# Reordered half-products for output column blocks 2 and 3 in the last chunk of each MLP, with per-block PSUM accumulators and moved transpose slots

A Trainium2 kernel in Tile, reviewed for correctness before it was run.

## The reference

~~~python
import jax, jax.numpy as jnp
from jax import lax
import numpy as np
D_MODEL = 2048
BATCH = 1
SEQ = 256
DEPTH = 2
CONV_DIM = D_MODEL // 2
CONV_WIDTH = 31
NSA_HEADS = 16
NSA_HEAD_DIM = 64
NSA_KV_HEADS = 4
NSA_GROUP = NSA_HEADS // NSA_KV_HEADS
N_BRANCH = 3
CMP_LEN = 32
CMP_STRIDE = 16
CMP_HIDDEN = 2 * NSA_HEAD_DIM
SEL_LEN = 64
SEL_TOPK = 16
WINDOW = 512
Q_BLOCK = 128
FORCE_BONUS = 1e3
NEG_INF = -1e30
POOL_WINDOWS = (2, 4, 8, 16)
POOL_GROUPS = len(POOL_WINDOWS)
POOL_DIM = D_MODEL // POOL_GROUPS
D_FF = 4 * D_MODEL
EPS = 1e-6
Q_COLS = NSA_HEADS * NSA_HEAD_DIM
KV_COLS = NSA_KV_HEADS * NSA_HEAD_DIM
GATE_COLS = NSA_HEADS * N_BRANCH
IN_COLS = 2 * CONV_DIM + Q_COLS + 2 * N_BRANCH * KV_COLS + GATE_COLS
N_EVEN = (DEPTH + 1) // 2
N_ODD = DEPTH // 2
kernel_name = "hybrid_conv_nsa_pool_block"
def rmsnorm(x, g):
    xf = x.astype(jnp.float32)
    r = lax.rsqrt(jnp.mean(xf * xf, axis=-1, keepdims=True) + EPS)
    return (xf * r * g.astype(jnp.float32)).astype(x.dtype)
def layernorm(x, g, b):
    xf = x.astype(jnp.float32)
    mu = jnp.mean(xf, axis=-1, keepdims=True)
    xc = xf - mu
    var = jnp.mean(xc * xc, axis=-1, keepdims=True)
    y = xc * lax.rsqrt(var + EPS) * g.astype(jnp.float32) + b.astype(jnp.float32)
    return y.astype(x.dtype)
def masked_softmax(s, mask):
    s = jnp.where(mask, s.astype(jnp.float32), NEG_INF)
    p = jax.nn.softmax(s, axis=-1)
    return jnp.where(mask, p, 0.0)
def causal_depthwise_conv(u, w, b):
    C = u.shape[-1]
    lhs = jnp.pad(u, ((0, 0), (CONV_WIDTH - 1, 0), (0, 0)))
    out = lax.conv_general_dilated(
        lhs, w[:, None, :].astype(u.dtype), window_strides=(1,), padding='VALID',
        dimension_numbers=('NWC', 'WIO', 'NWC'), feature_group_count=C)
    return out + b
def compress_blocks(k, pos, w1, w2):
    B, S, G, dh = k.shape
    ch = k.reshape(B, S // CMP_STRIDE, CMP_STRIDE, G, dh)
    blk = jnp.concatenate([ch[:, :-1], ch[:, 1:]], axis=2)
    blk = blk + pos[None, None, :, None, :]
    nc = blk.shape[1]
    blk = blk.transpose(0, 1, 3, 2, 4).reshape(B, nc, G, CMP_LEN * dh)
    h = jax.nn.silu(blk @ w1)
    return h @ w2
def nsa(q, k_c, v_c, k_s, v_s, k_w, v_w, gates, pos_k, pos_v, kw1, kw2, vw1, vw2):
    B, S, H, dh = q.shape
    G, R = NSA_KV_HEADS, NSA_GROUP
    scale = dh ** -0.5
    q = q.reshape(B, S, G, R, dh)
    gates = gates.reshape(B, S, G, R, N_BRANCH)
    kc = compress_blocks(k_c, pos_k, kw1, kw2)
    vc = compress_blocks(v_c, pos_v, vw1, vw2)
    nc = kc.shape[1]
    cmp_start = jnp.arange(nc) * CMP_STRIDE
    cmp_end = cmp_start + CMP_LEN - 1
    n_sel = S // SEL_LEN
    topk = min(SEL_TOPK, n_sel)
    sel_start = jnp.arange(n_sel) * SEL_LEN
    overlap = ((cmp_start[:, None] <= sel_start[None, :] + SEL_LEN - 1)
               & (cmp_end[:, None] >= sel_start[None, :])).astype(jnp.float32)
    ks_blk = k_s.reshape(B, n_sel, SEL_LEN, G, dh).transpose(0, 3, 1, 2, 4)
    vs_blk = v_s.reshape(B, n_sel, SEL_LEN, G, dh).transpose(0, 3, 1, 2, 4)
    gather = jax.vmap(jax.vmap(lambda blk, i: blk[i]))
    kw_pad = jnp.pad(k_w, ((0, 0), (WINDOW, 0), (0, 0), (0, 0)))
    vw_pad = jnp.pad(v_w, ((0, 0), (WINDOW, 0), (0, 0), (0, 0)))
    sel_j = jnp.arange(n_sel)
    sel_off = jnp.arange(SEL_LEN)
    win_off = jnp.arange(WINDOW + Q_BLOCK)
    def block_fn(bi):
        s0 = bi * Q_BLOCK
        qb = lax.dynamic_slice_in_dim(q, s0, Q_BLOCK, axis=1)
        gb = lax.dynamic_slice_in_dim(gates, s0, Q_BLOCK, axis=1)
        t = s0 + jnp.arange(Q_BLOCK)
        sc = jnp.einsum('bqgrd,bngd->bgrqn', qb, kc) * scale
        pc = masked_softmax(sc, cmp_end[None, :] <= t[:, None])
        oc = jnp.einsum('bgrqn,bngd->bqgrd', pc.astype(vc.dtype), vc)
        imp = jnp.einsum('bgrqn,nj->bgqj', pc, overlap)
        cur = t // SEL_LEN
        forced = (sel_j[None, :] == 0) | (sel_j[None, :] == cur[:, None]) | (sel_j[None, :] == cur[:, None] - 1)
        future = sel_j[None, :] > cur[:, None]
        imp = jnp.where(future, NEG_INF, imp + jnp.where(forced, FORCE_BONUS, 0.0))
        _, idx = lax.top_k(imp, topk)
        ks_sel = gather(ks_blk, idx)
        vs_sel = gather(vs_blk, idx)
        ss = jnp.einsum('bqgrd,bgqkld->bgrqkl', qb, ks_sel) * scale
        kpos = idx[..., None] * SEL_LEN + sel_off
        ms = (kpos <= t[:, None, None])[:, :, None]
        ps = masked_softmax(ss.reshape(B, G, R, Q_BLOCK, topk * SEL_LEN),
                            ms.reshape(B, G, 1, Q_BLOCK, topk * SEL_LEN))
        ps = ps.reshape(B, G, R, Q_BLOCK, topk, SEL_LEN).astype(vs_sel.dtype)
        os_ = jnp.einsum('bgrqkl,bgqkld->bqgrd', ps, vs_sel)
        kwb = lax.dynamic_slice_in_dim(kw_pad, s0, WINDOW + Q_BLOCK, axis=1)
        vwb = lax.dynamic_slice_in_dim(vw_pad, s0, WINDOW + Q_BLOCK, axis=1)
        wpos = s0 - WINDOW + win_off
        mw = ((wpos[None, :] <= t[:, None]) & (wpos[None, :] > t[:, None] - WINDOW)
              & (wpos[None, :] >= 0))
        sw = jnp.einsum('bqgrd,bkgd->bgrqk', qb, kwb) * scale
        pw = masked_softmax(sw, mw).astype(vwb.dtype)
        ow = jnp.einsum('bgrqk,bkgd->bqgrd', pw, vwb)
        return gb[..., 0:1] * oc + gb[..., 1:2] * os_ + gb[..., 2:3] * ow
    out = lax.map(block_fn, jnp.arange(S // Q_BLOCK))
    out = out.transpose(1, 0, 2, 3, 4, 5).reshape(B, S, H * dh)
    return out
def even_mixer(x, g, w_in, w_out, conv_w, conv_b, ln_g, ln_b,
               pos_k, pos_v, kw1, kw2, vw1, vw2):
    B, S, _ = x.shape
    xn = rmsnorm(x, g)
    proj = xn @ w_in
    sizes = [CONV_DIM, CONV_DIM, Q_COLS] + [KV_COLS] * (2 * N_BRANCH) + [GATE_COLS]
    cuts = list(np.cumsum(sizes)[:-1])
    a, gt, q, k_c, v_c, k_s, v_s, k_w, v_w, gl = jnp.split(proj, cuts, axis=-1)
    c = a * jax.nn.sigmoid(gt)
    c = causal_depthwise_conv(c, conv_w, conv_b)
    c = jax.nn.silu(layernorm(c, ln_g, ln_b))
    kv = lambda t_: t_.reshape(B, S, NSA_KV_HEADS, NSA_HEAD_DIM)
    o = nsa(q.reshape(B, S, NSA_HEADS, NSA_HEAD_DIM), kv(k_c), kv(v_c), kv(k_s), kv(v_s),
            kv(k_w), kv(v_w), jax.nn.sigmoid(gl.reshape(B, S, NSA_HEADS, N_BRANCH)),
            pos_k, pos_v, kw1, kw2, vw1, vw2)
    return jnp.concatenate([c, o], axis=-1) @ w_out
def odd_mixer(x, g, pool_w, pool_scale):
    B, S, _ = x.shape
    xn = rmsnorm(x, g).astype(jnp.float32)
    cs = jnp.cumsum(xn, axis=1)
    pos1 = jnp.arange(1, S + 1)
    parts = []
    for gi, w in enumerate(POOL_WINDOWS):
        sl = slice(gi * POOL_DIM, (gi + 1) * POOL_DIM)
        csg = cs[..., sl]
        shifted = jnp.pad(csg, ((0, 0), (w, 0), (0, 0)))[:, :S]
        cnt = jnp.minimum(pos1, w).astype(jnp.float32)
        parts.append((csg - shifted) / cnt[None, :, None] - xn[..., sl])
    p = jnp.stack(parts, axis=2).astype(x.dtype)
    y = jnp.einsum('bsgp,gpo->bsgo', p, pool_w).reshape(B, S, D_MODEL)
    return y * pool_scale
def mlp(x, g, w1, w2):
    h = rmsnorm(x, g) @ w1
    h = jnp.square(jax.nn.relu(h))
    return h @ w2
def setup_inputs(seed: int = 0) -> dict:
    key = jax.random.key(seed)
    ks = jax.random.split(key, 24)
    nrm = lambda k, shape, s: jax.random.normal(k, shape, jnp.float32) * s
    dh = NSA_HEAD_DIM
    return {
        "x": nrm(ks[0], (BATCH, SEQ, D_MODEL), 1.0),
        "mix_norm": 1.0 + nrm(ks[1], (DEPTH, D_MODEL), 0.02),
        "mlp_norm": 1.0 + nrm(ks[2], (DEPTH, D_MODEL), 0.02),
        "w_mlp_in": nrm(ks[3], (DEPTH, D_MODEL, D_FF), D_MODEL ** -0.5),
        "w_mlp_out": nrm(ks[4], (DEPTH, D_FF, D_MODEL), D_FF ** -0.5),
        "w_in": nrm(ks[5], (N_EVEN, D_MODEL, IN_COLS), D_MODEL ** -0.5),
        "w_out": nrm(ks[6], (N_EVEN, D_MODEL, D_MODEL), D_MODEL ** -0.5),
        "conv_w": nrm(ks[7], (N_EVEN, CONV_WIDTH, CONV_DIM), CONV_WIDTH ** -0.5),
        "conv_b": nrm(ks[8], (N_EVEN, CONV_DIM), 0.01),
        "conv_ln_g": 1.0 + nrm(ks[9], (N_EVEN, CONV_DIM), 0.02),
        "conv_ln_b": nrm(ks[10], (N_EVEN, CONV_DIM), 0.01),
        "cmp_pos_k": nrm(ks[11], (N_EVEN, CMP_LEN, dh), 0.1),
        "cmp_pos_v": nrm(ks[12], (N_EVEN, CMP_LEN, dh), 0.1),
        "cmp_k_w1": nrm(ks[13], (N_EVEN, CMP_LEN * dh, CMP_HIDDEN), (CMP_LEN * dh) ** -0.5),
        "cmp_k_w2": nrm(ks[14], (N_EVEN, CMP_HIDDEN, dh), CMP_HIDDEN ** -0.5),
        "cmp_v_w1": nrm(ks[15], (N_EVEN, CMP_LEN * dh, CMP_HIDDEN), (CMP_LEN * dh) ** -0.5),
        "cmp_v_w2": nrm(ks[16], (N_EVEN, CMP_HIDDEN, dh), CMP_HIDDEN ** -0.5),
        "pool_w": nrm(ks[17], (N_ODD, POOL_GROUPS, POOL_DIM, POOL_DIM), POOL_DIM ** -0.5),
        "pool_scale": 1.0 + nrm(ks[18], (N_ODD, D_MODEL), 0.02),
        "final_norm": 1.0 + nrm(ks[19], (D_MODEL,), 0.02),
    }
def reference(x, mix_norm, mlp_norm, w_mlp_in, w_mlp_out, w_in, w_out, conv_w, conv_b,
              conv_ln_g, conv_ln_b, cmp_pos_k, cmp_pos_v, cmp_k_w1, cmp_k_w2,
              cmp_v_w1, cmp_v_w2, pool_w, pool_scale, final_norm):
    for layer in range(DEPTH):
        i = layer // 2
        if layer % 2 == 0:
            x = x + even_mixer(x, mix_norm[layer], w_in[i], w_out[i], conv_w[i], conv_b[i],
                               conv_ln_g[i], conv_ln_b[i], cmp_pos_k[i], cmp_pos_v[i],
                               cmp_k_w1[i], cmp_k_w2[i], cmp_v_w1[i], cmp_v_w2[i])
        else:
            x = x + odd_mixer(x, mix_norm[layer], pool_w[i], pool_scale[i])
        x = x + mlp(x, mlp_norm[layer], w_mlp_in[layer], w_mlp_out[layer])
    return rmsnorm(x, final_norm)
_drawn_inputs = setup_inputs
def setup_inputs(seed=0):
    import zlib
    import numpy as np
    out = dict(_drawn_inputs(seed))
    spreads = {}
    factors = {'mix_norm': 3.814,
     'conv_b': 20.045,
     'conv_ln_g': 22.73,
     'conv_ln_b': 52.198,
     'cmp_pos_k': 8.0,
     'pool_scale': 17.466,
     'final_norm': 8.496,
     'mlp_norm': 7.187,
     'cmp_pos_v': 7.582}
    for name, (base, spread) in spreads.items():
        noise = np.random.default_rng([zlib.crc32(name.encode()), seed]).standard_normal(out[name].shape)
        drawn = base * np.exp(spread * noise) if base else spread * noise
        out[name] = __import__('jax').numpy.asarray(drawn.astype(out[name].dtype))
    for name, factor in factors.items():
        out[name] = (out[name] * factor).astype(out[name].dtype)
    return out
~~~

## The kernel before

This version passed the check below.

Parts that the change does not touch are left out, as marked.

~~~python
from contextlib import ExitStack
import numpy as np
import concourse.bass as bass
import concourse.tile as tile
from concourse import mybir
from concourse._compat import with_exitstack
F32 = mybir.dt.float32
F32R = mybir.dt.float32r
AF = mybir.ActivationFunctionType
ALU = mybir.AluOpType
AX = mybir.AxisListType.X
PSUM = bass.MemoryType.PSUM
P = 128
S = 256
D = 2048
FF = 8192
KT = D // P
CONV = 1024
CW = 31
HEADS = 16
DH = 64
NCMP = 15
EPS = 1e-6
NEG = -1e30
AHEAD_DMA = 2
AHEAD_SPLIT = 2
RAW_BUFS = 3
PLAIN = 4
WARM = 2
RHO, SLACK, CATCH_UP = 0.99, 1.0, 1.1
W_BUFS = 3
CHUNKS = 8
GROUPS = (2, 1, 3, 0)
MIX_UNITS = 52
LAST_TAP = (1, 0)
DENSE = 3
LN_FROM = 4
O_ORDER = ((0, 0), (1, 0), (0, 1), (1, 1), (2, 0), (2, 1), (3, 0), (3, 1))
V_MIX0, V_MIX1, V_MLP0, V_MLP1, V_CB, V_LNG, V_LNB, V_PK, V_PV, V_PS, V_GF = 0, 16, 32, 48, 64, 72, 80, 88, 104, 120, 136
POOL_W = (2, 4, 8, 16)
# ... lines 41 to 50 left out
class Weights:
# ... lines 52 to 58 left out
    def load(self, pieces=1):
# ... lines 60 to 62 left out
        if "z" in use:
            for tiles, name, bufs in ((self.z, "z", 2), (self.b, "b", 1)):
                t = tiles[use["set"]] = self.zpool.tile([P, D], F32, tag=name, bufs=bufs, name=name)
# ... lines 66 to 68 left out
        t = self.pool.tile([P, D], F32, tag="raw", bufs=RAW_BUFS, name="wraw")
# ... lines 70 to 90 left out
    def pieces(self):
        nc = self.nc
        while self.split < self.n:
            if self.split >= PLAIN:
                use = self.uses[self.split]
                raw = self.raw.pop(self.split) if "raw" in use else {"z": self.z, "b": self.b}[use["from"]][use["set"]]
                hi = self.pool.tile([P, D], F32R, tag="whi", bufs=W_BUFS, name="whi")
                lo = self.pool.tile([P, D], F32R, tag="wlo", bufs=W_BUFS, name="wlo")
# ... lines 99 to 128 left out
def trunk(ctx: ExitStack, tc: tile.TileContext, a: dict, out: bass.AP, dump: dict | None = None):
# ... lines 130 to 132 left out
    const = ctx.enter_context(tc.tile_pool(name="const", bufs=1, side="left"))
    wpool = ctx.enter_context(tc.tile_pool(name="wpool", bufs=1, side="left"))
    act = ctx.enter_context(tc.tile_pool(name="act", bufs=1, side="left"))
# ... lines 136 to 141 left out
    W = Weights(nc, vector, wpool, a["ws"], _uses())
    xraw = act.tile([P, KT, S], F32, tag="xr", bufs=1, name="xraw")
    vec = const.tile([P, a["vec"].shape[1]], F32, name="vec")
# ... lines 145 to 153 left out
    ident = const.tile([P, P], F32, name="ident")
    nc.scalar.dma_start(ident, a["ident"])
    identr = const.tile([P, P], F32R, name="identr")
    neg_half = const.tile([P, 2], F32, name="neg_half")
    vector.memset(neg_half, -0.5)
    nc.scalar.activation(const.tile([P, 2], F32, name="table"), neg_half, AF.Square)
    onesm = const.tile([P, P], F32, name="onesm")
    vector.memset(onesm, 1.0 / CONV)
    def rms(ss, scale=1.0 / D):
        ms = const.tile([P, 2], F32, tag="ms", bufs=2, name="ms")
        vector.tensor_scalar(ms, ss, scale, EPS, op0=ALU.mult, op1=ALU.add)
        r = const.tile([P, 2], F32, tag="r", bufs=2, name="r")
# ... lines 166 to 176 left out
    def turn_x(dc, g0, bank):
        xT[dc] = act.tile([P, 4, 512], F32R, tag="xT", bufs=4, name="xT")
        for h in range(2):
# ... lines 180 to 184 left out
            for f in range(2):
# ... lines 186 to 188 left out
                vector.scalar_tensor_tensor(o[:, 256:512], t[:, f], g, o[:, 0:256].bitcast(F32),
                                            op0=ALU.mult, op1=ALU.subtract)
    def by_token(acc, X, hi, lo, first, last, between=None, outer=False):
        order = [(k, tok) for k in range(4) for tok in range(2)]
        if outer:
            order.sort(key=lambda o: o[1])
        for n, (k, tok) in enumerate(order):
            xh, xl = (X[:, k, i * 256 + tok * P:i * 256 + (tok + 1) * P] for i in range(2))
            mm(acc[tok], xh, hi[:, k], start=(first and k == 0), stop=False)
            mm(acc[tok], xh, lo[:, k], start=False, stop=False)
            mm(acc[tok], xl, hi[:, k], start=False, stop=(last and k == 3))
            if between is not None and n % 2:
                between(n // 2)
    with ExitStack() as mx:
        mix = mx.enter_context(tc.tile_pool(name="mix", bufs=1, side="right", reuse_waits="tile"))
        ps1 = mx.enter_context(ExitStack())
        ps = ps1.enter_context(tc.tile_pool(name="ps1", bufs=1, space=PSUM, reuse_waits="tile"))
        def acc1(n=256, dt=F32):
            return ps.tile([P, 512], dt, tag="acc", bufs=8, name="acc")[:, 0:n]
        zeros = mix.tile([P, 512], F32, tag="p", bufs=3, name="zeros")
# ... lines 209 to 219 left out
        x32 = [mix.tile([P, 8, S], F32, tag="q8", bufs=2, name="x32") for _ in range(2)]
        sqt = mix.tile([P, 2, 4, S], F32, tag="e8", bufs=1, name="sq", padded_shape=[P, 2, 5, S])
# ... lines 222 to 233 left out
        r0 = const.tile([P, 2], F32, name="r0")
        rbc = mix.tile([P, S], F32, tag="row", bufs=4, name="rbc")
# ... lines 236 to 239 left out
        def split_x():
            lo = []
            for j in range(4):
# ... lines 243 to 245 left out
                t = act.tile([P, 4, 512], F32R, tag="xT", bufs=4, name="xT")
# ... lines 247 to 253 left out
        cw = const.tile([P, 8, CW], F32, name="cw")
# ... lines 255 to 272 left out
        def unit_cols(*accs):
            ws = [W.next(16) for _ in accs]
            for u in range(4):
                X = xT[u]
                for acc, w in zip(accs, ws):
                    for k in range(4):
                        kk_ = 4 * u + k
# ... lines 280 to 287 left out
                beside(u)
        def mm3_toks(acc, X, k, hi, lo, tok, first, last):
            xh, xl = X[:, k, tok * P:(tok + 1) * P], X[:, k, 256 + tok * P:256 + (tok + 1) * P]
            mm(acc, xh, hi, start=first, stop=False)
            mm(acc, xh, lo, start=False, stop=False)
            mm(acc, xl, hi, start=False, stop=last)
        csum = mix.tile([P, S], F32, name="csum")
        def conv_ops():
# ... lines 296 to 314 left out
        def glu(g, late_g, a, late_a, out):
            sg = mix.tile([P, 256], F32, tag="row", bufs=4, name="sg")
# ... lines 317 to 325 left out
        for ct in range(1, 8):
# ... lines 327 to 329 left out
            if ct == 1:
                ctile = act.tile([P, 8 * 286 + 8 * 256], F32, tag="xr", bufs=1, name="ctile")
# ... lines 332 to 339 left out
        for i in range(2):
            t = mix.tile([P, KT, P], F32, tag="q8", bufs=2, name="w1")
            nc.gpsimd.dma_start(t, a["cmp_w1"][i])
            w1.append(t)
        w2 = const.tile([P, 2, P], F32, name="w2")
        nc.gpsimd.dma_start(w2, a["cmp_w2"])
        wgl = []
        for i in range(2):
            t = mix.tile([P, 512], F32, tag="tt", bufs=3, name="wgl")[:, 0:384]
            nc.gpsimd.dma_start(t, a["wgl"][:, i * 384:(i + 1) * 384])
            wgl.append(t.rearrange("p (k f) -> p k f", k=8))
        kk = mix.tile([P, 2, 5, 256], F32, tag="e8", bufs=1, name="kk")
# ... lines 352 to 362 left out
        kk2 = mix.tile([P, 2, 2, 2, 256], F32R, name="kk2")
        klo = mix.tile([P, 2, 2, 2, 256], F32R, name="klo")
        v = mix.tile([P, 2, 2, 256], F32, name="v")
        def keys_values(br):
            for i in range(2):
                acc = acc1()
                unit_cols(acc)
                hi = mix.tile([P, 256], F32R, tag="row", bufs=4, name="khi")
# ... lines 371 to 375 left out
                for h in range(2):
                    for o in range(2):
                        nc.scalar.activation(kk2[64 * o:64 * o + 64, i, h, br], hi[64 * h:64 * h + 64].bitcast(F32), AF.Copy)
            accs = [acc1() for _ in range(2)]
            for u in range(2):
                hi, lo = W.next(8)
                for tok in range(2):
                    for k in range(8):
                        mm3_toks(accs[tok], xT[2 * u + k // 4], k % 4, hi[:, k], lo[:, k], tok,
                                 u == 0 and k == 0, u == 1 and k == 7)
                        if k % 4 == 3:
                            beside(2 * tok + k // 4)
            for tok in range(2):
                nc.scalar.activation(v[:, br, tok], accs[tok], AF.Copy)
        hid = mix.tile([P, 2, 4, 16], F32, name="hid")
        wg = [None]
        def hidden_steps(i):
# ... lines 393 to 398 left out
            def silu():
                pb = const.tile([P, 1], F32, tag="pb", bufs=2, name="pb")
                vector.tensor_copy(pb, pc[0][:, 60:61])
                hz = const.tile([P, 4, 15], F32, tag="hz", bufs=2, name="hz")
                vector.tensor_scalar(hz.rearrange("p g n -> p (g n)"), pc[0][:, 0:60], pb, None, op0=ALU.add)
                hs = const.tile([P, 4, 15], F32, tag="hs", bufs=2, name="hs")
# ... lines 405 to 408 left out
        def split_gates():
            w = mix.tile([P, KT, P], F32R, tag="q8", bufs=2, name="wg")
# ... lines 411 to 415 left out
        kcT = mix.tile([P, 2, 2, 2, 16], F32R, name="kcT")
        vb = mix.tile([P, 4, 4, 64], F32, name="vb")
# ... lines 418 to 426 left out
        hv = mix.tile([P, 4, 4, 32], F32, tag="p", bufs=3, name="hv")
# ... lines 428 to 446 left out
        gates = mix.tile([P, 2, HEADS, 3], F32, name="gates")
# ... lines 448 to 453 left out
        gT = mix.tile([P, 256], F32, tag="row", bufs=4, name="gT")
# ... lines 455 to 464 left out
        masks = const.tile([P, P + 33], F32, name="masks")
        nc.gpsimd.dma_start(masks, a["masks"])
        cmaskr = const.tile([P, P], F32R, name="cmaskr")
# ... lines 468 to 472 left out
        ps = ps2.enter_context(tc.tile_pool(name="ps2", bufs=1, space=PSUM, reuse_waits="tile"))
        o_tok = mix.tile([P, 2, 1024], F32, tag="e8", bufs=1, name="o_tok")
        qT, Pt, Tt, SM, PV, PC, PP, ab = {}, {}, {}, {}, {}, {}, {}, {}
        def bank(tag, dt=F32):
            return ps.tile([P, 512], dt, tag=tag, bufs=2, name=tag)
        def of_step(s):
            return s // 4, s // 2 % 2, 1 - s % 2
        def scores(s):
            j, half, tok = of_step(s)
            n = P * (tok + 1)
            S_ = bank("S")[:, 0:2 * n].rearrange("p (b k) -> p b k", b=2)
# ... lines 484 to 487 left out
            if s % 4 == 0:
                SM[j] = const.tile([P, 2, 2, 2], F32, tag="sums", bufs=4, name="sums")
            nb = const.tile([P, 2], F32, tag="nb", bufs=3, name="nb")
            p = mix.tile([P, 2, n], F32, tag="p", bufs=3, name="p", padded_shape=[P, 2, 256])
# ... lines 492 to 498 left out
        def transpose_p(s):
# ... lines 500 to 504 left out
            def evac():
                tt = mix.tile([P, n, P], F32, tag="tt", bufs=3, name="tt", padded_shape=[P, 4, P])
# ... lines 507 to 526 left out
        def combine(j):
            m, r = divmod(j, 4)
            w = const.tile([P, 2, 2, 2], F32, tag="w", bufs=2, name="w")
            vector.reciprocal(w, SM.pop(j))
            vector.tensor_mul(w, w, gates[:, :, 8 * m + r:8 * m + r + 5:4, 1:3])
            tmp = mix.tile([P, 2, 2, 2, 64], F32, tag="ln", bufs=3, name="cmb")
# ... lines 533 to 551 left out
        def cmp_scores(j):
# ... lines 553 to 559 left out
            if r == 0:
                PC[m] = mix.tile([P, 2, 2, 4, 16], F32, tag="row", bufs=4, name="scm")
            lo = const.tile([P, 2, 2, 16], F32, tag="sclo", bufs=2, name="sclo")
# ... lines 563 to 566 left out
        def cmp_max(m):
            PP[m] = mix.tile([P, 2, 2, 4, 32], F32, tag="ln", bufs=3, name="pp")
            nc.gpsimd.memset(PP[m], 0.0)
            cm = const.tile([P, 16], F32, tag="cm", bufs=2, name="cm")
# ... lines 571 to 576 left out
        def cmp_weigh(m):
            s3 = PC[m].rearrange("p t h r n -> p (t h r) n")
            sm = const.tile([P, 2, 2, 4], F32, tag="csm", bufs=2, name="csm")
# ... lines 580 to 590 left out
        def cmp_transpose(m):
# ... lines 592 to 597 left out
            pcT = mix.tile([P, 2, 2, P], F32, tag="ln", bufs=3, name="pcT")
# ... lines 599 to 611 left out
        def ln_mean():
# ... lines 613 to 615 left out
            ln["mean"] = mix.tile([P, 256], F32, tag="row", bufs=4, name="mean")
# ... lines 617 to 621 left out
        def ln_square(i):
            ln[i] = mix.tile([P, 2, 256], F32, tag="ln", bufs=3, name="sq")
# ... lines 624 to 636 left out
        def ln_rows():
            transposed()
            out = mix.tile([P, 256], F32, tag="row", bufs=4, name="rstd")
# ... lines 640 to 647 left out
        def ln_sigmoid(i):
            ln[i] = mix.tile([P, 2, 256], F32, tag="ln", bufs=3, name="lsg")
# ... lines 650 to 657 left out
        def y_part(i, h):
            if i % 2 == 0 and yc[i // 2] is None:
                yc[i // 2] = mix.tile([P, 4, 512], F32R, tag="q8", bufs=2, name="yc")
# ... lines 661 to 673 left out
        def o_transposed(m, b):
            if not yo:
                yo.extend(act.tile([P, 4, 512], F32R, tag="xT", bufs=4, name="yo") for _ in range(2))
# ... lines 677 to 686 left out
        for j in range(8):
# ... lines 688 to 690 left out
            qT[j] = mix.tile([P, 2, 256], F32R, tag="q", bufs=2, name="q")
# ... lines 692 to 723 left out
        def load_x(i, n, tag, bufs):
            t = (act if tag == "xT" else mix).tile([P, 2, n * 512], F32, tag=tag, bufs=bufs, name="xt",
                                                   padded_shape=[P, 2, 1024])
            nc.sync.dma_start(t, a["xn"][:, :, i * 512:(i + n) * 512])
            for q in range(n):
                xt[i + q] = t[:, :, q * 512:(q + 1) * 512]
        load_x(0, 2, "xT", 4)
        load_x(2, 1, "xT", 4)
        def o_half():
            if ln_steps and conv is None and len(steps) <= LN_FROM:
                ln_steps.pop(0)()
            for _ in range(2 if len(steps) > DENSE else 1):
                if steps:
                    steps.pop(0)()
            pump()
        def out_unit(acc, Y, u, between, done):
            hi, lo = W.next()
            def quarter(q):
                W.quarter(q)
                between()
            by_token(acc, Y, hi, lo, u == 0, u == 1, quarter, u == 1)
            if u == 1:
                done()
        accs = {}
        for dc, u in O_ORDER:
            if (dc, u) == (1, 0):
                while len(steps) > 4:
                    steps.pop(0)()
            if u == 0:
                accs[dc] = [bank("S" if dc % 2 else "acc") for _ in range(2)]
            if u == 1 and dc == 0:
                while steps:
                    steps.pop(0)()
                o_transposed(1, 0)
                o_transposed(1, 1)
                load_x(3, 1, "e8", 1)
            def add():
                for tok in range(2):
                    d = xt[dc][:, tok]
                    vector.tensor_add(d, d, accs[dc][tok])
            out_unit(accs[dc], yo[u], u, o_half, add)
            if (dc, u) == LAST_TAP:
                pump(all=True)
        while len(ln_steps) > 2:
            ln_steps.pop(0)()
        if "cacc" in dump:
            nc.sync.dma_start(dump["cacc"], cacc)
        if "o_tok" in dump:
            nc.sync.dma_start(dump["o_tok"], o_tok)
        ps2.close()
        ps = ctx.enter_context(tc.tile_pool(name="ps3", bufs=1, space=PSUM, reuse_waits="tile"))
        def bank3():
            return ps.tile([P, 512], F32, tag="acc", bufs=8, name="acc")
        x = act.tile([P, 2, D], F32, tag="xr", bufs=1, name="x")
        turns = []
        def beside_conv():
            if ln_steps:
                ln_steps.pop(0)()
            elif turns:
                turns.pop(0)()
        for dc, u in O_ORDER:
            if u == 0:
                accs[dc] = [bank3() for _ in range(2)]
            def finish():
                for tok in range(2):
                    vector.tensor_add(x[:, tok, dc * 512:(dc + 1) * 512], xt[dc][:, tok], accs[dc][tok])
                turns.extend([lambda: None, lambda dc=dc: turn_x(dc, V_MLP0, bank3)])
            out_unit(accs[dc], yc[u], u, beside_conv, finish)
        if "x1" in dump:
            nc.sync.dma_start(dump["x1"], x)
    W.lead, W.cut = 1, 2
    mlp = ctx.enter_context(tc.tile_pool(name="mlp", bufs=1, side="right", reuse_waits="tile"))
    def ssq_tile():
        return mlp.tile([P, 2, 4], F32, tag="ssq", bufs=2, name="ssq")
    def add_squares(tok, dc, ssq):
        j = mlp.tile([P, 512], mybir.dt.bfloat16, tag="sq", bufs=1, name="sq")
        nc.scalar.activation(j, x[:, tok, dc * 512:(dc + 1) * 512], AF.Square, accum_out=ssq[:, tok, dc:dc + 1])
    def token_ms(ssq):
        n = ssq.shape[1]
        ms = const.tile([P, 2], F32, tag="ms", bufs=2, name="ms")[:, 0:n]
        vector.tensor_reduce(ms, ssq, axis=AX, op=ALU.add)
        vector.tensor_scalar(ms, ms, 1.0 / D, EPS, op0=ALU.mult, op1=ALU.add)
        return ms
    def factor(ssq):
        n = ssq.shape[1]
        r = const.tile([P, 2], F32, tag="r", bufs=2, name="r")[:, 0:n]
        nc.gpsimd.tensor_tensor(r, token_ms(ssq), neg_half[:, 0:n], op=ALU.pow)
        return r
    def form(tag):
        if tag == "f21":
            return mlp.tile([P, 1024], F32R, tag="t", bufs=3, name=tag)
        return mlp.tile([P, 1024], F32R, tag=tag, bufs=1, name=tag)
    def hidden(acc, out):
        nc.scalar.activation(out, acc, AF.Relu)
        nc.scalar.activation(out, out, AF.Square)
    def unit_wide(acc):
        hi, lo = W.next(16)
        for k in range(16):
            Xh, Xl = (xT[k // 4][:, k % 4, i * 256:(i + 1) * 256] for i in range(2))
            mm(acc, hi[:, k], Xh, start=(k == 0), stop=False)
            mm(acc, hi[:, k], Xl, start=False, stop=False)
            mm(acc, lo[:, k], Xh, start=False, stop=(k == 15))
    def t_tile():
        return mlp.tile([P, 4, 256], F32, tag="t", bufs=3, name="t")
    def first_hidden(order, turns=()):
        accs = [bank3()[:, 0:256] for _ in range(4)]
        T[0, 0] = t_tile()
        for u in range(4):
            hi, lo = W.next()
            for ft in range(4):
                f = slice(ft * P, (ft + 1) * P)
                for k in range(4):
                    Xh, Xl = (xT[order[u]][:, k, i * 256:(i + 1) * 256] for i in range(2))
                    mm(accs[ft], hi[:, k, f], Xh, start=(u == 0 and k == 0), stop=False)
                    mm(accs[ft], hi[:, k, f], Xl, start=False, stop=False)
                    mm(accs[ft], lo[:, k, f], Xh, start=False, stop=(u == 3 and k == 3))
                if u == 3:
                    hidden(accs[ft], T[0, 0][:, ft])
                elif ft == 1 and turns:
                    turns.pop(0)()
            yield
    T, F, sums, pending = {}, {}, {}, []
    def quarter(c, tok, half):
        return T[c, half][:, :, tok * P:(tok + 1) * P]
    def make(tag, src):
        def rounded():
            F[tag] = form(tag).rearrange("p (k t) -> p k t", k=4)
            nc.scalar.activation(F[tag][:, :, 0:P], src(), AF.Copy)
        def rest():
            vector.tensor_sub(F[tag][:, :, P:2 * P], src(), F[tag][:, :, 0:P].bitcast(F32))
            pending.remove(tag)
        pending.append(tag)
        W.queue += [rounded, rest]
    def make_sum(c, tag):
        def add():
            s = sums[tag] = mlp.tile([P, 4, P], F32, tag="s", bufs=3, name="s")
            if tag == "s1":
                vector.tensor_sub(s, quarter(c, 1, 0), quarter(c, 1, 1))
            elif tag == "s2":
                vector.tensor_sub(s, sums["s1"], quarter(c, 0, 0))
            elif tag == "s3":
                vector.tensor_sub(s, quarter(c, 0, 0), quarter(c, 1, 0))
            else:
                vector.tensor_add(s, sums["s2"], quarter(c, 0, 1))
        W.queue.append(add)
        make(tag, lambda: sums[tag])
    def made(tag):
        while tag in pending:
            W.queue.pop(0)()
        return F[tag]
    def product(acc, tag, first):
        hi, lo = W.next()
        X = made(tag)
        for k in range(4):
            xh, xl = X[:, k, 0:P], X[:, k, P:2 * P]
            mm(acc, xh, hi[:, k], start=(first and k == 0), stop=False, skip_group_check=True)
            mm(acc, xh, lo[:, k], start=False, stop=False, skip_group_check=True)
            mm(acc, xl, hi[:, k], start=False, stop=(k == 3), skip_group_check=True)
    def run_mlp(after, first, at_last=lambda: None):
        ssq = ssq_tile()
        r2 = const.tile([P, 2], F32, tag="r2", bufs=2, name="r2")
        nr2 = const.tile([P, 2], F32, tag="nr2", bufs=2, name="nr2")
        def update(tok, dc, acc, r=r2):
            o = x[:, tok, dc * 512:(dc + 1) * 512]
            vector.scalar_tensor_tensor(o, acc, r[:, tok:tok + 1], o, op0=ALU.mult, op1=ALU.add)
        def tile_of(c, j):
            if j % 4 == 0:
                T[c, j // 4] = t_tile()
            acc = bank3()[:, 0:256]
            unit_wide(acc)
            hidden(acc, T[c, j // 4][:, j % 4])
        for _ in first():
            pass
        make("f11", lambda: quarter(0, 0, 0))
        make_sum(0, "s3")
        for j in range(4, 8):
            tile_of(0, j)
            for tok in range(2):
                add_squares(tok, j - 4, ssq)
        vector.reciprocal(r2, token_ms(ssq))
        vector.tensor_scalar(nr2, r2, -1.0, None, op0=ALU.mult)
        def second_half(c):
            make("f12", lambda: quarter(c, 0, 1))
            for tag in ("s1", "s2", "s4"):
                make_sum(c, tag)
        second_half(0)
        make("f22", lambda: quarter(0, 1, 1))
        later = []
        for c in range(CHUNKS):
            last = c == CHUNKS - 1
            for s in range(1 if last else 2):
                d0, d1 = 2 * s, 2 * s + 1
                A, C = bank3(), bank3()
                n, acc = [4 * s], []
                def done(tok, dc):
                    if last:
                        later.extend(after(tok, dc))
                def turn():
                    if last and later:
                        later.pop(0)()
                def g():
                    if last:
                        other(2 + n[0] // 2, n[0] % 2)
                    else:
                        tile_of(c + 1, n[0])
                    n[0] += 1
                def other(dc, half):
                    if half == 0:
                        acc[:] = [bank3() for _ in range(2)]
                    hi, lo = W.next()
                    X = [made(tag) for tag in (("f11", "f21"), ("f12", "f22"))[half]]
                    order = [(k, tok) for k in range(4) for tok in range(2)]
                    if half:
                        order.sort(key=lambda o: o[1])
                    for k, tok in order:
                        xh, xl = X[tok][:, k, 0:P], X[tok][:, k, P:2 * P]
                        mm(acc[tok], xh, hi[:, k], start=(half == 0 and k == 0), stop=False)
                        mm(acc[tok], xh, lo[:, k], start=False, stop=False)
                        mm(acc[tok], xl, hi[:, k], start=False, stop=(half == 1 and k == 3))
                        if half and k == 3:
                            update(tok, dc, acc[tok])
                            done(tok, dc)
                product(A, "f11", True)
                if last:
                    at_last()
                update(0, d0, A)
                if s:
                    make("f11", lambda c=c: quarter(c + 1, 0, 0))
                g()
                B = bank3()
                product(B, "f12", True)
                update(0, d0, B)
                done(0, d0)
                product(C, "s1", True)
                update(1, d1, C)
                if c == CHUNKS - 2 and s:
                    make("f21", lambda c=c: quarter(c + 1, 1, 0))
                g()
                product(A, "s2", False)
                update(0, d1, A, nr2)
                product(C, "s4", False)
                update(0, d1, C)
                done(0, d1)
                turn()
                g()
                product(A, "s3", False)
                if last:
                    made("f22")
                update(1, d1, A, nr2)
                done(1, d1)
                if s:
                    make_sum(c + 1, "s3")
                g()
                turn()
                if s:
                    second_half(c + 1)
                product(A, "f22", False)
                update(1, d0, A)
                done(1, d0)
                turn()
            if not last:
                make("f22", lambda c=c: quarter(c + 1, 1, 1))
        return later
    pm = mlp.tile([P, 3, 4, P], F32R, name="pm")
    def load_pm(i):
        pmf = mlp.tile([P, 4, P], F32, tag="s", bufs=3, name="pmf")
        nc.scalar.dma_start(pmf.rearrange("p g t -> p (g t)"), a["pm"][:, i * 512:(i + 1) * 512])
        return lambda: nc.scalar.activation(pm[:, i], pmf, AF.Copy)
    W.zpool = mlp
    pm_parts = []
    count = mlp.tile([P, 2, 4], F32, name="count")
    nc.scalar.dma_start(count, a["count"])
    def row(of, halves):
        for h in range(2):
            nc.scalar.dma_start(halves[h], of[:, h * 1024:(h + 1) * 1024].to_broadcast([P, 1024]))
        return [halves[i // 2][:, i % 2 * 512:i % 2 * 512 + 512] for i in range(4)]
    ssq1 = ssq_tile()
    ps_row, complete = [], set()
    def after0(tok, dc):
        add_squares(tok, dc, ssq1)
        if (tok, dc) == (1, 1):
            pm_parts.extend(load_pm(i) for i in range(3))
            ps_row.extend(row(a["pool_scale"], [t_tile().rearrange("p k t -> p (k t)") for _ in range(2)]))
        elif pm_parts:
            pm_parts.pop(0)()
        complete.add((tok, dc))
        return [lambda: turn_x(dc, V_MIX1, bank3)] if (1 - tok, dc) in complete else []
    later = run_mlp(after0, lambda: first_hidden(range(4), turns))
    if "x2" in dump:
        nc.sync.dma_start(dump["x2"], x)
    def pool_project(gi, midway=lambda: None):
        hi, lo = W.next()
        acc = [bank3() for _ in range(2)]
        by_token(acc, xT[gi], hi, lo, True, True, lambda k: midway() if k == 1 else None)
        return acc
    def pool_split(gi, acc):
        z = [form(("s2", "s3", "s4", "f22")[2 * (gi % 2) + tok]).rearrange("p (i f) -> p i f", i=2) for tok in range(2)]
        for tok in range(2):
            nc.scalar.activation(z[tok][:, 0], acc[tok], AF.Copy, scale=r1[:, tok:tok + 1])
        for tok in range(2):
            vector.scalar_tensor_tensor(z[tok][:, 1], acc[tok], r1[:, tok:tok + 1], z[tok][:, 0].bitcast(F32),
                                        op0=ALU.mult, op1=ALU.subtract)
        return z
    def pool_mean(gi, z):
        for to in range(2):
            acc = bank3()
            terms = [(tok, i) for tok in range(to + 1) for i in range(2)]
            for n, (tok, i) in enumerate(terms):
                mm(acc, pm[:, tok + to, gi], z[tok][:, i], start=(n == 0), stop=(n == len(terms) - 1))
            c = slice(gi * 512, (gi + 1) * 512)
            t = mlp.tile([P, 512], F32, tag="s", bufs=3, name="pt")
            vector.scalar_tensor_tensor(t, acc, count[:, to, gi:gi + 1], ps_row[gi], op0=ALU.mult, op1=ALU.mult)
            vector.tensor_add(x[:, to, c], x[:, to, c], t)
    def pool_and_first():
        units = first_hidden(GROUPS, [lambda gi=gi: turn_x(gi, V_MLP1, bank3) for gi in GROUPS[1:]])
        next(units)
        pool_mean(GROUPS[2], z2)
        next(units)
        pool_mean(GROUPS[3], z3)
        yield from units
    proj0 = pool_project(GROUPS[0])
    r1 = factor(ssq1)
    for f in later:
        f()
    proj1 = pool_project(GROUPS[1])
    z0 = pool_split(0, proj0)
    proj2 = pool_project(GROUPS[2], lambda: pool_mean(GROUPS[0], z0))
    z1 = pool_split(1, proj1)
    proj3 = pool_project(GROUPS[3], lambda: turn_x(GROUPS[0], V_MLP1, bank3))
    z2 = pool_split(2, proj2)
    pool_mean(GROUPS[1], z1)
    z3 = pool_split(3, proj3)
    ssq2 = ssq_tile()
    gf_row, complete = [], []
    def load_gf():
        t = act.tile([P, D], F32, tag="xT", bufs=4, name="gf")
        gf_row.extend(row(a["final_norm"], [t[:, h * 1024:(h + 1) * 1024] for h in range(2)]))
    def last(tok, dc):
        add_squares(tok, dc, ssq2)
        c = slice(dc * 512, (dc + 1) * 512)
        vector.tensor_mul(x[:, tok, c], x[:, tok, c], gf_row[dc])
        complete.append(tok)
        if complete.count(tok) == 4:
            rs = factor(ssq2[:, tok:tok + 1])
            for h in range(2):
                c = slice(h * 1024, (h + 1) * 1024)
                if h:
                    vector.tensor_scalar(x[:, tok, c], x[:, tok, c], rs, None, op0=ALU.mult)
                else:
                    nc.scalar.activation(x[:, tok, c], x[:, tok, c], AF.Copy, scale=rs)
                nc.sync.dma_start(out[:, tok, c], x[:, tok, c])
        return []
    run_mlp(last, pool_and_first, load_gf)
def _units(w, k, f):
    K, F = w.shape
    u = w.reshape(K // (k * P), k, P, F // f, f).transpose(3, 0, 2, 1, 4)
    return u.reshape(-1, P, k * f)
def _uses():
    uses, sets = [], 0
    def raw(n):
        at = of[0]
        of[0] += n
        return [{"raw": at + i} for i in range(n)]
    of = [0]
    uses += raw(MIX_UNITS)
    for layer in range(2):
        if layer:
            uses += raw(4)
        uses += raw(8)
        for _ in range(2 * CHUNKS - 1):
            w11, w21, w22, w12 = (u["raw"] for u in raw(4))
            g, i = raw(4), sets
            z = lambda **kw: {"set": i, "from": "z", **kw}
            uses += [z(z=w11, b=w12), {**g[0], "add_b": i, "more_b": w22}, {"raw": w21}, z(), {**g[1], "add_raw": i},
                     z(more_z=w21), {"raw": w22}, g[2], {"set": i, "from": "b"}, g[3], z()]
            sets += 1
    return uses
def _layout(i):
    f = np.float32
    n = {k: np.asarray(v) for k, v in i.items()}
    w_in, w_out = n["w_in"][0], n["w_out"][0]
    col = lambda c0, m=512: w_in[:, c0:c0 + m]
    q = w_in[:, 2048:3072].reshape(D, 2, 2, 4, 64).transpose(0, 1, 3, 2, 4).reshape(D, 1024)
    glu = [_units(col(c, 1024), 16, P) for c in (1024, 0)]
    parts = [np.stack(glu, 1).reshape(-1, P, D), _units(col(3072), 16, P)]
    for c in (3584, 4096):
        parts += [_units(col(c, 256), 16, P), _units(col(c + 256, 256), 8, 256)]
    parts += [_units(q, 16, P)]
    for half in (w_out[1024:], w_out[:1024]):
        u = _units(half, 4, 512).reshape(4, 2, P, D)
        parts.append(np.stack([u[o] for o in O_ORDER]))
    def mlp(l):
        w1, w2 = n["w_mlp_in"][l], n["w_mlp_out"][l]
        yield _units(w1[:, :512], 4, 512)[list(GROUPS) if l else slice(None)]
        yield _units(w1[:, 512:1024], 16, P)
        for c in range(CHUNKS):
            u = _units(w2[c * 1024:(c + 1) * 1024], 4, 512).reshape(4, 2, P, D)
            for s in range(2 if c < CHUNKS - 1 else 1):
                yield np.stack([u[2 * s, 0], u[2 * s, 1], u[2 * s + 1, 1], u[2 * s + 1, 0]])
                if c < CHUNKS - 1:
                    f = (c + 1) * 1024 + s * 512
                    yield _units(w1[:, f:f + 512], 16, P)
                else:
                    yield u[2:].reshape(4, P, D)
    parts += list(mlp(0))
    parts += [_units(n["pool_w"][0][g], 4, 512) for g in GROUPS]
    parts += list(mlp(1))
    rows = [n["mix_norm"], n["mlp_norm"], n["conv_b"], n["conv_ln_g"], n["conv_ln_b"], n["cmp_pos_k"], n["cmp_pos_v"],
            n["pool_scale"], n["final_norm"]]
    vec = np.concatenate([r.reshape(-1, P) for r in rows]).T
    w1 = np.stack([n[k][0].reshape(KT, P, P).transpose(1, 0, 2) for k in ("cmp_k_w1", "cmp_v_w1")])
    w2 = np.stack([np.concatenate([n[k][0]] * 2, 1) for k in ("cmp_k_w2", "cmp_v_w2")], 1)
    t = np.arange(S)
    cm = np.where(t[None, :P] <= t[:P, None], 0.0, NEG)
    ok = (np.arange(16)[None] * 16 + 31 <= t[:, None]) & (np.arange(16)[None] < NCMP)
    madd = np.where(ok, 0.0, NEG).reshape(2, P, 16).transpose(1, 0, 2).reshape(P, 32)
    valid = ok.any(1)[:P, None]
    pm = np.zeros((S, 4, S))
    cnt = np.minimum(t[None] + 1, np.array(POOL_W)[:, None])
    for g, w in enumerate(POOL_W):
        back = t[None, :] - t[:, None]
        pm[:, g] = ((back >= 0) & (back < w)) - (back == 0) * cnt[g][None]
    pm = np.stack([pm[:P, :, :P], pm[:P, :, P:], pm[P:, :, P:]], 1).reshape(P, 1536)
    count = (1.0 / cnt).reshape(4, 2, P).transpose(2, 1, 0)
    c = np.ascontiguousarray
    return {
        "xT": c(n["x"][0].T.reshape(KT, P, S).transpose(1, 0, 2)),
        "ws": np.concatenate(parts),
        "wgl": c(w_in[:, 4608:].reshape(KT, P, 48).transpose(1, 0, 2).reshape(P, KT * 48)),
        "cmp_w1": c(w1), "cmp_w2": c(w2), "vec": c(vec),
        "cw": c(n["conv_w"][0].reshape(CW, 8, P).transpose(2, 1, 0)),
        "ident": np.eye(P, dtype=f), "masks": np.concatenate([cm, madd, valid], 1).astype(f), "pm": pm.astype(f),
        "count": c(count.astype(f)), "pool_scale": n["pool_scale"], "final_norm": n["final_norm"][None],
        "xn": c(n["x"][0].reshape(2, P, D).transpose(1, 0, 2)),
    }
def kernel(**inputs):
    import concourse.bacc as bacc
    from concourse.bass_utils import run_bass_kernel_spmd
    arrays = _layout(inputs)
    nc = bacc.Bacc("TRN2", target_bir_lowering=False, num_devices=1)
    aps = {k: nc.dram_tensor(f"in_{k}", v.shape, mybir.dt.from_np(v.dtype), kind="ExternalInput").ap()
           for k, v in arrays.items()}
    out = nc.dram_tensor("out", (P, 2, D), F32, kind="ExternalOutput").ap()
# ... lines 1167 to 1171 left out
~~~

## The change

In the last chunk of each MLP, four plain half-products for column blocks 2 and 3 fill the gaps between the seven Winograd products for blocks 0 and 1. The change runs both first halves (`f11`, `f21`) before both second halves (`f12`, `f22`), so `f22` is needed one gap later and its rounding has more time to finish. Each block keeps its own pair of accumulators in `accs[dc]`. The transpose hook moves to after the `s3` product, and the explicit `made("f22")` goes because the third gap now makes it.

~~~diff
--- before.py
+++ after.py
@@ -913,24 +913,25 @@
             last = c == CHUNKS - 1
             for s in range(1 if last else 2):
                 d0, d1 = 2 * s, 2 * s + 1
                 A, C = bank3(), bank3()
-                n, acc = [4 * s], []
+                n, accs = [4 * s], {}
                 def done(tok, dc):
                     if last:
                         later.extend(after(tok, dc))
                 def turn():
                     if last and later:
                         later.pop(0)()
                 def g():
                     if last:
-                        other(2 + n[0] // 2, n[0] % 2)
+                        other(2 + n[0] % 2, n[0] // 2)
                     else:
                         tile_of(c + 1, n[0])
                     n[0] += 1
                 def other(dc, half):
                     if half == 0:
-                        acc[:] = [bank3() for _ in range(2)]
+                        accs[dc] = [bank3() for _ in range(2)]
+                    acc = accs[dc]
                     hi, lo = W.next()
                     X = [made(tag) for tag in (("f11", "f21"), ("f12", "f22"))[half]]
                     order = [(k, tok) for k in range(4) for tok in range(2)]
                     if half:
@@ -963,15 +964,13 @@
                 update(0, d1, A, nr2)
                 product(C, "s4", False)
                 update(0, d1, C)
                 done(0, d1)
-                turn()
                 g()
                 product(A, "s3", False)
-                if last:
-                    made("f22")
                 update(1, d1, A, nr2)
                 done(1, d1)
+                turn()
                 if s:
                     make_sum(c + 1, "s3")
                 g()
                 turn()
~~~

## The check

The check is the build for the chip, then a run in the instruction-level simulator with its race detector on. The run must end, and the outputs must be finite and agree with the reference within bounds. The ways it can end:

A. it passes
B. a data race: two accesses to the same memory (SBUF, PSUM or DRAM) that nothing orders, a PSUM bank conflict among them
C. a semaphore race: a wait that different increments can meet, or an increment or clear that is not ordered with a wait and can change what the wait sees
D. deadlock or hang: instructions wait on each other for ever, whether the build finds the cycle, the simulator stops, or the run times out
E. NaN or inf turns up in an output or on the way
F. wrong values: finite, but they differ from the reference by more than the check allows
G. a read of memory that was never written or still holds another tile's data, or an access out of bounds
H. the build refuses the kernel: no space, an operand or instruction that the hardware rules do not allow, or a check of the builder such as low-precision accumulation
I. the chip stops the program with an error

## The review, before the run

**PSUM banks.** In the last chunk the live banks are `A`, `C`, `accs[2]` (2), `accs[3]` (2), and `B` for a short time. `B` is drained by `update(0, d0, B)` just after `f12`, and `accs[3]` is first written after that. Even without that release the total is 7 of 8. `C` is free after `s4` and `accs[2]` after the third gap. The moved `turn()` therefore runs with only `A` and `accs[3]` held, which leaves five banks for `turn_x`. No slot cycle is visible.

**Accumulation groups.** Each `acc[tok]` is a full `[P, 512]` fp32 bank. The Trainium skill's PSUM page says a starting matmul clears written bits over its whole bank, so separate banks keep the interleaved groups independent. Start is at `half == 0 and k == 0` and stop at `half == 1 and k == 3`, once per bank. `accs` is keyed by `dc`, so the second half finds the right pair. Safe.

**Operand forms.** The new trips are (2,0), (3,0), (2,1), (3,1). Trips 0 and 1 need `f11` and `f21`, and trips 2 and 3 need `f12` and `f22`. `f22` for chunk 7 is queued at the end of chunk 6, and trip 2 calls `made` on it. That comes before `s3`, so dropping the explicit call loses nothing. `f21` has its last reader earlier than before, so its `t` slot is released sooner.

**`t` and `s` tiles in `after0`.** At (1,1) the code allocates two pool-scale rows in `t` and three `pmf` tiles in `s`. By then every reader of `T[7,*]` and of the sums has been issued. Safe.

**Completion order.** The sequence is (0,0), (0,1), (0,2), (1,2), (1,1), (0,3), (1,3), (1,0). Three calls still follow (1,1), so all three `pm_parts` run. The removed `turn()` would have found `later` empty. Transposes run as 2, 1, 3, with 0 left over, which still suits `GROUPS = (2, 1, 3, 0)`. In `last`, each token still reaches four completions after its final update.

**Weight stream, the place that deserves least trust.** `other` takes its weight with a bare `W.next()`. That call returns the next unit of a fixed sequence and knows nothing of `dc` or `half`. `_uses` places `g[0]`, `g[1]`, `g[2]`, `g[3]` in the four gaps, with `g = raw(4)` consecutive in `ws`.

`_layout` fills those four with `yield u[2:].reshape(4, P, D)`. Here `u` is `_units(...).reshape(4, 2, P, D)`, and `_units` transposes column blocks ahead of contraction blocks. The stored order is therefore (2,0), (2,1), (3,0), (3,1), which matches the old `other(2 + n[0] // 2, n[0] % 2)`. The new call is `other(2 + n[0] % 2, n[0] // 2)`, and the diff touches neither `_layout` nor `_uses`.

- Gap 0: wants (2,0), gets (2,0).
- Gap 1: wants (3,0), gets (2,1).
- Gap 2: wants (2,1), gets (3,0).
- Gap 3: wants (3,1), gets (3,1).

Block 3 thus multiplies hidden features of half 0 by weights for half 1 of block 2, and block 2 has the mirror error. All shapes are `[P, 4, 512]`, so neither the builder nor the race detector has anything to object to.

**Size of the error.** In each of blocks 2 and 3, 512 of 8192 hidden features use unrelated weights. The error variance is about 2/16 of the MLP output, so the relative rms error is about 0.35 over columns 1024 to 2047. With `mlp_norm` scaled by about 7 and a squared ReLU, the MLP term dominates the residual, and the fault recurs in layer 1. The final norm cannot hide this. Values stay finite.

Chances: A 3%, B 1%, C 0.5%, D 2%, E 0.5%, F 91%, G 1%, H 0.5%, I 0.5%.

Forecast: F

## The result

The version gave wrong values.

~~~text
output 0 (1, 256, 2048): relative error 3.053e-01 (under 2e-2 is asked for); farthest at (0, 17, 1965): -3.5514111518859863 for 12.22105884552002
~~~

## The repair

A later version passed the same check. Against the failing version:

~~~diff
--- before.py
+++ after.py
@@ -1117,19 +1117,19 @@
         yield _units(w1[:, 512:1024], 16, P)
         for c in range(CHUNKS):
             u = _units(w2[c * 1024:(c + 1) * 1024], 4, 512).reshape(4, 2, P, D)
             for s in range(2 if c < CHUNKS - 1 else 1):
                 yield np.stack([u[2 * s, 0], u[2 * s, 1], u[2 * s + 1, 1], u[2 * s + 1, 0]])
                 if c < CHUNKS - 1:
                     f = (c + 1) * 1024 + s * 512
                     yield _units(w1[:, f:f + 512], 16, P)
                 else:
-                    yield u[2:].reshape(4, P, D)
+                    yield u[2:].transpose(1, 0, 2, 3).reshape(4, P, D)
     parts += list(mlp(0))
     parts += [_units(n["pool_w"][0][g], 4, 512) for g in GROUPS]
     parts += list(mlp(1))
     rows = [n["mix_norm"], n["mlp_norm"], n["conv_b"], n["conv_ln_g"], n["conv_ln_b"], n["cmp_pos_k"], n["cmp_pos_v"],
             n["pool_scale"], n["final_norm"]]
     vec = np.concatenate([r.reshape(-1, P) for r in rows]).T
     w1 = np.stack([n[k][0].reshape(KT, P, P).transpose(1, 0, 2) for k in ("cmp_k_w1", "cmp_v_w1")])
     w2 = np.stack([np.concatenate([n[k][0]] * 2, 1) for k in ("cmp_k_w2", "cmp_v_w2")], 1)
     t = np.arange(S)
~~~

## Why

**The fault.** The change renumbers the four gap products of the last chunk and leaves the weight stream as it was. The consumer is `other(2 + n[0] % 2, n[0] // 2)`. The producer, in `_layout`, is `yield u[2:].reshape(4, P, D)`.

`other` fetches its operand with a bare `W.next()`. The arguments `dc` and `half` choose the accumulators and the hidden forms, but not the weights. `_uses` puts `g[0]` to `g[3]`, taken consecutively by `raw(4)`, at the four places where `g()` is called. So the order stored in `ws` must equal the order of the calls.

`u` has shape `(4, 2, P, D)`, column block first and contraction half second. `u[2:].reshape(4, P, D)` therefore stores (2,0), (2,1), (3,0), (3,1). The old call walked that order. In the last chunk `n[0]` runs 0, 1, 2, 3, and the new call asks for (2,0), (3,0), (2,1), (3,1).

- Trips 0 and 3 get the right unit.
- Trip 1 multiplies `f11` and `f21` by `u[2, 1]` and adds the product to block 3.
- Trip 2 multiplies `f12` and `f22` by `u[3, 0]` and adds the product to block 2.

Each of blocks 2 and 3 thus has one group of 512 hidden features, out of 8192, multiplied by unrelated weights. If the products are of similar size, the error variance is about 2/16 of the MLP term, or 0.35 relative rms in those columns. Spread over all columns that is about 0.25 for one MLP. The same happens in both layers, and layer 1 carries layer 0's damage into every column.

The tool reports 3.053e-01, of that order. Its farthest element, column 1965, lies in block 3 (1536 to 2047). Every unit has the same shape and every value is finite, so the run ended and only the comparison failed.

**The repair.** One line changes: `yield u[2:].transpose(1, 0, 2, 3).reshape(4, P, D)`. It stores (2,0), (3,0), (2,1), (3,1), which is what the new calls ask for. `mlp(l)` runs for both layers, so both are corrected. This is a cure: each product now gets its own weights.

**What is not at fault.** The repaired version keeps the `accs` dictionary, the moved `turn()` and the missing `made("f22")`, and it passed. Those lines are cleared. The explicit `made("f22")` was already redundant before the change, since the old trip 1 asked for `f22` in an earlier gap.

Restoring `other(2 + n[0] // 2, n[0] % 2)` with the old layout should also give right values, at the cost of the new schedule (not run).

**Not settled.** The exact definition of the tool's relative error is not shown, nor how 3.053e-01 divides between the two layers.

## On a chip

The fault would do the same harm on a chip: the host writes the weight units to DRAM in one order and the kernel consumes them in another, so the chip would compute finite wrong sums with nothing to report. This rests on the code of `_layout`, `_uses` and `other`; no run on a chip is shown.

## The review in hindsight

The review named the cause and chose the right letter. The deciding step was to notice that `W.next()` "returns the next unit of a fixed sequence and knows nothing of `dc` or `half`", and then to look for the code that fixes that sequence. Expanding `u[2:].reshape(4, P, D)` into four pairs and setting them beside the four calls showed gaps 1 and 2 crossed.

Its clearances of banks, accumulation groups, operand forms and the moved `turn()` agree with the later version, which passed with all of those lines unchanged.

Its size estimate, 0.35 over half the columns, was never turned into a figure for the whole output. The statement that the MLP term dominates the residual was argued from the input factors and not computed. Neither affected the forecast, since the bound asked for is 2e-2.

## What to carry to other kernels

When a change reorders the consumers of a weight stream that is read by position, write out the index pairs in call order and in stored order, and compare them one by one. The array that fixes the stored order may lie far from the loop, in host layout code that the diff does not touch. An exchange of equal-shaped units in the host array changes nothing that the build or the race detector looks at, so in a check like this one the comparison with the reference is what shows it.
